# A change to a kernel

A Trainium2 kernel in raw Bass. Each change is traced through the code before it is run; then its result is given, and at the end why.

## The inputs

From the reference program:

~~~python
D_MODEL = 1024
BATCH = 1
SEQ = 4096
DEPTH = 1
CHUNK = 64
N_MIXERS = 4
HEAD_DIM = 64
W_MIX = D_MODEL
N_HEADS = W_MIX // HEAD_DIM
N_KV_HEADS = 4
KV_W = N_KV_HEADS * HEAD_DIM
SWA_WINDOW = 128
SWA_PREV_CHUNKS = SWA_WINDOW // CHUNK - 1
CHUNK_PREV = 8
REL_CLIP = 128
CONV_WIDTH = 3
N_MEM = 256
MEM_HEADS = 4
MEM_HEAD_DIM = 128
MEM_W = MEM_HEADS * MEM_HEAD_DIM
BRANCH_W = W_MIX + MEM_W
DECAY_LORA = 64
ICLR_LORA = 64
RWKV_HEADS = N_HEADS
RWKV_HEAD_DIM = HEAD_DIM
GN_EPS = 64e-5
NORM_EPS = 1e-6
NEG_INF = -1e30
P_A = 3 * W_MIX
P_B = W_MIX + 2 * KV_W
P_C = 3 * W_MIX
P_D = 3 * W_MIX + DECAY_LORA + ICLR_LORA
P_MIX = (P_A, P_B, P_C, P_D)
kernel_name = 'interleaved_chunk_causal_hybrid_trunk'
_drawn_inputs = setup_inputs
def setup_inputs(seed: int = 0) -> dict:
    key = jax.random.key(seed)
    ks = jax.random.split(key, 26)
    f32 = jnp.float32
    def nrm(k, shape, scale):
        return jax.random.normal(k, shape, f32) * scale
    n_a, n_b, n_c, n_d = _n_of(0), _n_of(1), _n_of(2), _n_of(3)
    extra = BRANCH_W + MEM_W
    return {
        'x': nrm(ks[0], (BATCH, SEQ, D_MODEL), 1.0),
        'mem': nrm(ks[1], (BATCH, N_MEM, D_MODEL), 1.0),
        'pre_norm': 1.0 + nrm(ks[2], (DEPTH, D_MODEL), 0.1),
        'post_norm': 1.0 + nrm(ks[3], (DEPTH, D_MODEL), 0.1),
        'mem_norm': 1.0 + nrm(ks[4], (DEPTH, D_MODEL), 0.1),
        'w_mem_kv': nrm(ks[5], (DEPTH, D_MODEL, 2 * MEM_W), D_MODEL ** -0.5),
        'w_out': nrm(ks[6], (DEPTH, BRANCH_W, D_MODEL), BRANCH_W ** -0.5),
        'w_in_a': nrm(ks[7], (n_a, D_MODEL, P_A + extra), D_MODEL ** -0.5),
        'conv_a': nrm(ks[8], (n_a, CONV_WIDTH, W_MIX), CONV_WIDTH ** -0.5),
        'w_in_b': nrm(ks[9], (n_b, D_MODEL, P_B + extra), D_MODEL ** -0.5),
        'sinks_b': nrm(ks[10], (n_b, N_HEADS), 1.0),
        'w_in_c': nrm(ks[11], (n_c, D_MODEL, P_C + extra), D_MODEL ** -0.5),
        'relbias_c': nrm(ks[12], (n_c, N_HEADS, 2 * REL_CLIP + 1), 0.5),
        'w_in_d': nrm(ks[13], (n_d, D_MODEL, P_D + extra), D_MODEL ** -0.5),
        'mu_d': jax.random.uniform(ks[14], (n_d, P_D), f32, 0.0, 1.0),
        'w0_d': jax.random.uniform(ks[15], (n_d, W_MIX), f32, -2.0, 4.0),
        'w2_d': nrm(ks[16], (n_d, DECAY_LORA, W_MIX), DECAY_LORA ** -0.5),
        'a0_d': nrm(ks[17], (n_d, W_MIX), 0.5),
        'a2_d': nrm(ks[18], (n_d, ICLR_LORA, W_MIX), ICLR_LORA ** -0.5),
        'kk_d': 0.85 + nrm(ks[19], (n_d, W_MIX), 0.1),
        'ka_d': 1.0 + nrm(ks[20], (n_d, W_MIX), 0.1),
        'rk_d': nrm(ks[21], (n_d, W_MIX), 0.1),
        'lnw_d': 1.0 + nrm(ks[22], (n_d, W_MIX), 0.1),
        'lnb_d': nrm(ks[23], (n_d, W_MIX), 0.02),
    }
def setup_inputs(seed=0):
    import zlib
    import numpy as np
    out = dict(_drawn_inputs(seed))
    spreads = {}
    factors = {'mem_norm': 7.083}
    for name, (base, spread) in spreads.items():
        noise = np.random.default_rng([zlib.crc32(name.encode()), seed]).standard_normal(out[name].shape)
        drawn = base * np.exp(spread * noise) if base else spread * noise
        out[name] = __import__('jax').numpy.asarray(drawn.astype(out[name].dtype))
    for name, factor in factors.items():
        out[name] = (out[name] * factor).astype(out[name].dtype)
    return out
~~~

## The kernel

This version passes the check below. Parts that the changes do not touch are left out, as marked.

~~~python
from contextlib import ExitStack
import concourse.bass as bass
from concourse import mybir
P = 128
D = 1024
SEQ = 4096
T = 512
NT = SEQ // T
SUB = T // P
KT = D // P
HK = KT // 2
CONV = 3
HALO = CONV - 1
MH = 4
HD = 128
NM = 256
MT = NM // P
BR = D + MH * HD
BT = BR // P
HALF = 512
EPS = 1e-6
SCALE = HD ** -0.5
MACROS = NT // 2
PAIRS = 20
PRODUCTS = 7
ALL_PAIRS = MACROS * PAIRS
STEPS = PAIRS * PRODUCTS
DIRECT = 2
UNITS0 = (PAIRS - DIRECT) * PRODUCTS
KINDS = ["m", "m"] + ["c", "u", "b", "g"] * 4 + ["q", "q"]
FIRST_C, FIRST_Q = 2, 18
LAST_ROWS = list(range(18, PAIRS)) + list(range(18))
SECOND_ROWS = list(range(DIRECT, 18)) + list(range(DIRECT)) + list(range(18, PAIRS))
LATE = [PAIRS + SECOND_ROWS.index(n) for n in range(DIRECT)]
LATE_RAW_AT = 96
WARM = (26, 14)
R1, R5, R6, R3, R7, R2, R4, M0, M1 = range(PRODUCTS + 2)
SLOTS = 4
CHUNKS = 6
UNIT = 2 * HALF
X_AFTER = {2: 0, 3: 2, 4: 1, 5: 3}
OUT = MACROS
OUT_PAIRS = NT * SUB // 2
LAST_PAIR = ALL_PAIRS + OUT_PAIRS - 1
FIRST_ORDER = [R1, R5, R6, R3, R7, R2, R4, M0, M1]
OUT_ORDER = [R1, R5, R6, R3, M0, R7, R2, M1, R4]
OUT_STEPS = [(ALL_PAIRS + j, r) for j in range(OUT_PAIRS) for r in (OUT_ORDER if j else FIRST_ORDER)]
OUT_X_AT = {122: R1, 123: R5, 124: R6, 125: R3}
SUMS_MACRO = MACROS - 2
# ... lines 50 to 55 stand in the diff
SCORE_AT = [34 + 79 * n // (HEADS - 1) for n in range(HEADS)]
TURN_AT = [s + 3 for s in SCORE_AT]
WEIGH_AT = [s + 4 for s in SCORE_AT]
ORDER = [(p, r) for p in range(DIRECT, ALL_PAIRS) for r in range(PRODUCTS)]
UNIT_OF = {}
KV_UNIT = {}
for _p, _r in ORDER:
    UNIT_OF[_p, _r] = len(UNIT_OF) + len(KV_UNIT)
    _s = (_p - (MACROS - 1) * PAIRS) * PRODUCTS + _r
    if _s in KV_AT:
        for _h in range(2):
            KV_UNIT[KV_AT.index(_s), _h] = len(UNIT_OF) + len(KV_UNIT)
FIRST_OUT = len(UNIT_OF) + len(KV_UNIT)
for _p, _r in OUT_STEPS:
    UNIT_OF[_p, _r] = len(UNIT_OF) + len(KV_UNIT)
ALL_UNITS = len(UNIT_OF) + len(KV_UNIT)
BUILT = {u: n for n, u in enumerate(sorted([u for (p, r), u in UNIT_OF.items() if p < PAIRS or p in LATE or p >= ALL_PAIRS]
                                           + list(KV_UNIT.values())))}
LOADS = {}
for _u in range(ALL_UNITS):
    if _u not in BUILT:
        LOADS[_u] = sum(1 for v in LOADS if v % SLOTS == _u % SLOTS) + 1
KEPT = {u for (p, r), u in UNIT_OF.items() if p < PAIRS or p in LATE}
def kept_to(u):
    return sum(v in KEPT for v in range(u % SLOTS, u + 1, SLOTS))
X11, X21, X22, X12, G0, G1 = range(6)
FIRST_UNITS = [(p, x) for x in (X11, X21, X12, X22) for p in range(DIRECT)]
FIRST_PLACES = [0, 1, 3, 4, 2, 5, 6, 7]
FIRST = FIRST_UNITS + [(p, x) for half in ((X11, X21), (X12, X22)) for p in range(DIRECT) for x in half]
PLACE, TIMES, WAS = {}, {}, {}
for _i, _p in enumerate(list(range(PAIRS)) + LATE + list(range(ALL_PAIRS, ALL_PAIRS + OUT_PAIRS))):
    for _x in (X11, X21, X22, X12) if _p < ALL_PAIRS else (X11, X21, X22, X12, G0, G1):
        if _p < DIRECT:
            _n = FIRST_PLACES[FIRST_UNITS.index((_p, _x))]
        elif _p < ALL_PAIRS:
            _n = (0, 1, 3, 4, 2, 5)[(4 * (_i - DIRECT) + _x) % CHUNKS]
        elif _x in (X22, G0, G1):
            _n = (2, 4, 5)[((X22, G0, G1).index(_x) + _p) % 3]
        else:
            _n = {X11: 0, X21: 1, X12: 3}[_x]
        _before = [k for k in PLACE if PLACE[k] == _n]
        PLACE[_p, _x], TIMES[_p, _x] = _n, len(_before) + 1
        if _before:
            WAS[_p, _x] = _before[-1]
def row_of(p):
    return {1: SECOND_ROWS, MACROS - 1: LAST_ROWS}.get(p // PAIRS, range(PAIRS))[p % PAIRS]
# ... lines 102 to 105 left out
def built_pair(p):
    if p < PAIRS:
        return p - DIRECT
    return PAIRS - DIRECT + (LATE.index(p) if p in LATE else DIRECT + p - ALL_PAIRS)
# ... lines 110 to 113 left out
def hop_count(m, r):
    return (R2, M0, R3, R5, R6, R7, R4).index(r) + 1 if m == 0 else m * PRODUCTS + r + 1
def trunk(nc, x, x_t, mem, mem_x, in_gains, post_g, conv, w_in, w_kv, w_conv, w_mem, out):
# ... lines 117 to 121 left out
    with ExitStack() as ctx:
# ... lines 123 to 170 left out
        mem_in = at("mem_in", X_AT, [KT, NM])
        mem_hi = at("mem_hi", X_AT + 8 * KB, [KT, NM], f32r)
        mem_lo = at("mem_lo", X_AT + 16 * KB, [KT, NM], f32r)
        raw_kv = [raws[:, 0:2, :], raws[:, 2:4, :]]
        out_sums = raws[:, 0:4, :]
        k_hi = at("k_hi", X_AT, [MH, NM], f32r)
        k_lo = at("k_lo", X_AT + 4 * KB, [MH, NM], f32r)
        probs = at("probs", X_AT + 8 * KB, [2, SUB, NM])
# ... lines 179 to 198 left out
        rs_kept = nc.dram_tensor("rs_kept", [NT + 1, T], f32, kind="Internal").ap()
        spread_rs = [psum[:, 4, :], psum[:, 5, :]]
        kv_out = psum[:, 5, 0:NM]
# ... lines 202 to 208 left out
        mem_kept = nc.dram_tensor("mem_kept", [NT * SUB, P, MH, P], f32, kind="Internal").ap()
        q_kept = nc.dram_tensor("q_kept", [MACROS, MH, 2, P, T], f32, kind="Internal").ap()
        m_kept = nc.dram_tensor("m_kept", [MACROS, MH, 2, P, T], f32, kind="Internal").ap()
        sums_kept = nc.dram_tensor("sums_kept", [4, P, HK, HALF], f32, kind="Internal").ap()
        g_kept = nc.dram_tensor("g_kept", [NT * SUB, 2, P, HK, P], f32, kind="Internal").ap()
# ... lines 214 to 317 left out
        def raw_used(eng, p, x):
            if p < DIRECT:
                eng.wait_ge(first_unit_lo, FIRST_UNITS.index((p, x)) + 1)
# ... lines 321 to 330 left out
        def mix_free(eng, p):
            if p == ALL_PAIRS:
                eng.wait_ge(g_kept_dma, 32 * 4 * MACROS)
# ... lines 334 to 341 left out
            return hop_hi[:, slot, x, :], hop_lo[:, slot, x, :]
        def first_output(n):
            p, x = FIRST[(4 if n < 4 else 8) + n]
            f, t = int(x == X22), n // 4
            return p, f, t, psum[:, (6 + f if p == 0 else 4 + f) if t else p + 2 * f, :]
        TEMP = {R3: u2[:], R7: p5[:], R2: s1[:]}
        def temp(p, r):
            return TEMP[r]
        def silu_count(p, r):
            if p < DIRECT:
                return (6, 8)[p]
            return 4 * count("mg", p) + ORDER_OF[r]
        OF = {R3: 1, R7: 3, R2: 0, R4: 2}
        ORDER_OF = {R3: 1, R7: 2, R2: 3, R4: 4}
        def temp_free(eng, p, r):
            kind = kind_of(p)
            if kind in "qcy":
                eng.wait_ge({R3: c12_done, R7: c22_done, R2: c11_done}[r], seven_to(p))
            elif kind == "m":
                eng.wait_ge(silu_done, silu_count(p, r))
            else:
                eng.wait_ge({"u": z_done, "b": b_used, "g": gated}[kind], 4 * conv_group(p) + ORDER_OF[r])
        def sums_before(p, r):
            return 4 * built_pair(p) + min(r, 4)
        def conv_group(p):
            return (p // PAIRS) * 4 + (row_of(p) - FIRST_C) // 4
        def zb_free(eng, p):
            m = p // PAIRS
            if kind_of(p) == "q":
                if row_of(p) > FIRST_Q:
                    eng.wait_ge(q_kept_dma, 16 * (2 * m + 1))
                elif m < MACROS - 1:
                    eng.wait_ge(tap0_done, 4 * 4 * (m + 1))
                    eng.wait_ge(halo_out, 2 * 4 * (m + 1))
                else:
                    eng.wait_ge(q_kept_dma, 16 * 2 * m)
            elif row_of(p) > FIRST_C:
                eng.wait_ge(tap0_done, 4 * conv_group(p))
                eng.wait_ge(halo_out, 2 * conv_group(p))
            elif m:
                eng.wait_ge(q_kept_dma, 16 * count("q", p))
            else:
                eng.wait_ge(m_kept_dma, 16 * 2)
# ... lines 385 to 391 stand in the diff
            if tile == NT:
                return mem_x.rearrange("(p c) d -> p c d", c=NM // P)[:, c, :]
            return x[tile * T:(tile + 1) * T, :].rearrange("(p c) d -> p c d", c=SUB)[:, c, :]
        @block.sync
        def _(sp):
            def load_raw(p, x):
                if (p, x) in WAS:
                    raw_used(sp, *WAS[p, x])
                if p < ALL_PAIRS:
                    src = w_in[row_of(p), x]
                else:
                    sub = 2 * (p - ALL_PAIRS) + (x in (X21, X22, G1))
                    if x in (G0, G1):
                        for h in range(2):
                            sp.wait_ge(mem_kept_dma[h], 16 * MH // 2 * (sub // SUB + 1))
                        src = flat(mem_kept[sub])
                    else:
                        sp.wait_ge(g_kept_dma, 32 * 4 * (sub // (2 * SUB) + 1))
                        src = flat(g_kept[sub, 1 * (x in (X22, X12))])
                sp.dma_start(raw(p, x), src).then_inc(raw_dma[PLACE[p, x]], 16)
            def load_x(n, m):
                tile, half = n % 2, n // 2
                sp.dma_start(x_in[:, tile, half * HK:(half + 1) * HK, :],
                             x_t[2 * m + tile][:, half * HK:(half + 1) * HK, :]).then_inc(x_dma[n], 16)
            def load_out(r):
                src = {R1: w_conv[0, :, 0:HK, :], R2: w_conv[0, :, HK:, :], R3: w_conv[1, :, HK:, :],
                       R7: sums_kept[0], R4: sums_kept[1], R5: sums_kept[2], R6: sums_kept[3]}[r]
                sp.dma_start(OUT_OF[r], src).then_inc(x_dma[OUT_LOAD[r][0]], 16)
            def load_unit(p, r):
                u = UNIT_OF[p, r]
                slot = u % SLOTS
                sp.wait_ge(unit_done, u - SLOTS + 1)
                if u - SLOTS in KEPT:
                    sp.wait_ge(slot_kept[slot], 16 * kept_to(u - SLOTS))
                sp.dma_start(flat(slots[:, slot, :, :].bitcast(f32)),
                             w_split[row_of(p) * PRODUCTS + r]).then_inc(slot_dma[slot], 16)
            def keep_unit(p, r):
                u = UNIT_OF[p, r]
                slot = u % SLOTS
                sp.wait_ge(w_lo, BUILT[u] + 1)
                sp.dma_start(w_split[row_of(p) * PRODUCTS + r],
                             flat(slots[:, slot, :, :].bitcast(f32))).then_inc(slot_kept[slot], 16)
            def load_first_rows(tile):
# ... lines 435 to 481 left out
            for m in range(1, MACROS):
                for i in range(PAIRS):
                    p = m * PAIRS + i
                    for r in range(PRODUCTS):
# ... lines 486 to 499 left out
                        if m + 1 < MACROS:
# ... lines 501 to 510 left out
                        if now in KV_AT and KV_AT.index(now) + 2 < KV_BLOCKS:
                            load_kv(KV_AT.index(now) + 2)
# ... lines 513 to 531 left out
                            for x in (X11, X21, X22, X12, G0, G1):
                                load_raw(ALL_PAIRS, x)
                    if i in X_AFTER and m + 1 < MACROS:
                        sp.wait_ge(hop_lo_done, (m + 1) * PRODUCTS)
                        load_x(X_AFTER[i], m + 1)
            sp.wait_ge(hop_lo_done, OUT * PRODUCTS + R6 + 1)
            load_out(R4)
            sp.wait_ge(tap0_done, 4 * 4 * MACROS)
            sp.wait_ge(halo_out, 2 * 4 * MACROS)
            sp.dma_start(w_raw[:], w_mem[0]).then_inc(w_mem_dma[0], 16)
            sp.wait_ge(hop_lo_done, OUT * PRODUCTS + R3 + 1)
            sp.dma_start(Y22, w_mem[1]).then_inc(w_mem_dma[1], 16)
            for p in range(ALL_PAIRS + 1, LAST_PAIR + 1):
                for x in (X11, X21, X22, X12, G0, G1):
                    load_raw(p, x)
            n = NT * SUB - 1
            for half in range(2):
                part = slice(half * HALF, (half + 1) * HALF)
                sp.wait_ge(y_final, n + half + 1)
                sp.dma_start(out[n * P:(n + 1) * P, part], x_res[n % XP][:, part]).then_inc(out_last, 16)
            sp.wait_ge(out_last, 32)
        @block.gpsimd
        def _(pool):
            pool.dma_start(gains[:], in_gains).then_inc(small_dma, 16)
            pool.dma_start(conv_w[:], conv).then_inc(small_dma, 16)
            pool.memset(ones[:], 1.0).then_inc(consts_set, 1)
            pool.memset(eps[:], EPS).then_inc(consts_set, 1)
            pool.memset(z_halo[:], 0.0).then_inc(consts_set, 1)
            pool.memset(ident[:], 0.0).then_inc(consts_set, 1)
            pool.wait_ge(consts_set, 4)
            pool.affine_select(out=ident[:], in_=ident[:], compare_op=ALU.not_equal, fill=1.0, base=0,
                               pattern=[[-1, P]], channel_multiplier=1).then_inc(consts_set, 1)
            def load_row(tile, c):
                if tile == 2 and c == 0:
                    pool.wait_ge(first_unit_lo, len(FIRST_UNITS))
                pool.wait_ge(squared, SUB * tile + c)
                pool.dma_start(row[:], rows_of(tile, c)).then_inc(row_dma, 16)
            def spread_wide(tile, n=T):
                pool.wait_ge(rs_done, tile + 1)
                pool.dma_start(rs_kept[tile, 0:n].rearrange("(p c) -> p c", p=P), tok_rs[:, tile % 2, 0:n // P]).then_inc(rs_out_dma, 16)
                pool.wait_ge(rs_out_dma, 16 * (tile - 1))
                pool.wait_ge(normed, KT * tile)
                pool.dma_start(rs_wide[:, 0:n], rs_kept[tile, 0:n].partition_broadcast(P)).then_inc(rs_wide_dma, 16)
# ... lines 575 to 589 stand in the diff
                m, i, kind = p // PAIRS, row_of(p), kind_of(p)
                if kind == "q":
                    pool.wait_ge(c12_done, seven_to(p))
                    pool.wait_ge(c22_done, seven_to(p))
                    pool.wait_ge(c11_done, seven_to(p))
                    pool.wait_ge(copied, count("qcy", p) + 1)
                    pool.dma_start(kept_as(q_kept, m, i - FIRST_Q), zb[:, :, HALO:]).then_inc(q_kept_dma, 16)
                if kind == "m":
                    pool.wait_ge(silu_done, silu_count(p, R4))
                    pool.dma_start(kept_as(m_kept, m, i), zb[:, :, HALO:] if p == 1 else mix[:]).then_inc(m_kept_dma, 16)
                if kind == "g":
                    group = (i - FIRST_C) // 4
                    pool.wait_ge(gated, 4 * (count("g", p) + 1))
                    for f in range(2):
                        pool.dma_start(g_kept[2 * SUB * m:2 * SUB * (m + 1), group // 2, :, group % 2 * 2 + f, :].rearrange("s p n -> p s n"),
                                       flat(mix[:, 2 * f:2 * f + 2, :]).rearrange("p (s n) -> p s n", n=P)).then_inc(g_kept_dma, 16)
            def keep_gated(n):
                t, h = divmod(n, MH)
                pool.wait_ge(mem_gated, n + 1)
                pool.dma_start(mem_kept[t * SUB:(t + 1) * SUB, :, h, :].rearrange("s p n -> p s n"),
                               gated_mem[:, n % 2, :].rearrange("p (s n) -> p s n", n=P)).then_inc(mem_kept_dma[n % 2], 16)
            def out_sums_in(k):
                if k:
                    pool.wait_ge(sums_kept_dma, 16 * k)
                for tile in range(2):
                    pool.dma_start(out_sums[:, 2 * tile:2 * tile + 2, :], w_conv[tile, :, k:KT:HK, :]).then_inc(out_raw_dma, 16)
            def out_sums_out(k):
                pool.wait_ge(out_sum_done, 4 * (k + 1))
                pool.dma_start(sums_kept[:, :, k, :].rearrange("s p n -> p s n"), out_sums).then_inc(sums_kept_dma, 16)
            for p in range((MACROS - 1) * PAIRS):
                m, i = divmod(p, PAIRS)
                for step in range(PRODUCTS * i, PRODUCTS * (i + 1)):
                    rows(m, step)
                keep(p)
                if m == SUMS_MACRO and i in SUMS_AFTER:
                    k = SUMS_AFTER.index(i)
                    if k == 0:
                        pool.wait_ge(w_lo, BUILT[UNIT_OF[LATE[-1], R4]] + 1)
                    if k:
                        out_sums_out(k - 1)
                    if k < HK:
# ... lines 631 to 640 stand in the diff
                    if step == WEIGH_AT[n] + 1:
                        keep_gated(n)
            keep(ALL_PAIRS - 1)
            def load_residual(n):
                if n >= XP:
                    pool.wait_ge(out_dma[n % XP], 16 * (n // XP))
                pool.dma_start(x_res[n % XP], x[n * P:(n + 1) * P, :]).then_inc(x_res_dma[n % XP], 16)
            for h in range(2):
                pool.wait_ge(mem_kept_dma[h], 16 * HEADS // 2)
            pool.dma_start(post_gain[:], post_g).then_inc(post_dma, 16)
            pool.wait_ge(w_mem_lo, 1)
            load_residual(0)
            load_residual(1)
            for n in range(NT * SUB - 1):
                if n + 2 < NT * SUB:
                    load_residual(n + 2)
                pool.wait_ge(y_final, n + 1)
                pool.dma_start(out[n * P:(n + 1) * P, :], x_res[n % XP]).then_inc(out_dma[n % XP], 16)
            for n in range(XP):
                pool.wait_ge(out_dma[n], 16 * len(range(n, NT * SUB - 1, XP)))
        @block.scalar
        def _(act):
            def square(tile, c):
                if tile < 2:
                    src = first_rows[:, tile, c, :]
                    act.wait_ge(first_row_dma[tile][c], 16)
                else:
                    src = row[:]
                    act.wait_ge(row_dma, 16 * (SUB * (tile - 2) + c + 1))
                    act.wait_ge(sd_done, tile - 1)
                nc.scalar.activation(src, src, ACT.Square, accum_out=tok_sq[:, tile % 2, c:c + 1]).then_inc(squared, 1)
            def root(tile, n=T):
                act.wait_ge(squared, SUB * tile + n // P)
                if tile >= 2:
                    act.wait_ge(rs_done, tile - 1)
                nc.scalar.activation(tok_sd[:, tile % 2, 0:n // P], tok_sq[:, tile % 2, 0:n // P], ACT.Sqrt,
                                     scale=1.0 / D, bias=eps[:]).then_inc(sd_done, 1)
            def build_hi(u, src):
                slot = u % SLOTS
                if u >= SLOTS:
                    act.wait_ge(unit_done, u - SLOTS + 1)
                    if u - SLOTS in KEPT:
                        act.wait_ge(slot_kept[slot], 16 * kept_to(u - SLOTS))
# ... lines 684 to 690 left out
            def ahead(m, step):
# ... lines 692 to 694 left out
                elif m == MACROS - 1 and n >= STEPS:
# ... lines 696 to 751 left out
                            act.wait_ge(g_kept_dma, 32 * count("g", p))
                    if r == R4:
                        if kind == "g" and conv_group(p):
                            act.wait_ge(gated, 4 * conv_group(p))
                        dst, src = (st[:] if kind == "g" else mix[:, OF[r], :]), a
                    else:
                        act.wait_ge({R3: c12_done, R7: c22_done, R2: c11_done}[r], seven_to(p))
                        src = temp(p, r)
                        dst = src if kind == "g" else mix[:, OF[r], :]
                    nc.scalar.activation(dst, src, ACT.Silu).then_inc(silu_done, 1)
            def keys_values(b):
                act.wait_ge(unit_done, KV_UNIT[b, 1] + 1)
                if b < MH:
                    nc.scalar.activation(k_hi[:, b, :], kv_out, ACT.Copy).then_inc(kv_hi_done, 1)
                elif b == KV_BLOCKS - 1:
                    nc.scalar.activation(flat(v_hi[:]), flat(v_out), ACT.Copy).then_inc(kv_hi_done, 1)
            def query(n):
                act.wait_ge(q_dma[n % 2], 16 * (n // 2 + 1))
                if n:
                    act.wait_ge(scores_done, n)
                nc.scalar.activation(q_hi[:], q_raw[n % 2], ACT.Copy).then_inc(q_hi_done, 1)
            def soften(n):
                act.wait_ge(nmax_done, n + 1)
                if n >= 2:
                    act.wait_ge(turned_done, n - 1)
                for s in range(SUB):
                    nc.scalar.activation(probs[:, n % 2, s, :], scores[:, s, :], ACT.Exp, scale=SCALE, bias=nmax[:, s:s + 1],
                                         accum_out=rsum[:, s:s + 1]).then_inc(exp_done, 1)
            def turned(n):
                act.wait_ge(turned_done, n + 1)
                if n:
                    act.wait_ge(pv_done, n)
                for a in range(MT):
                    nc.scalar.activation(pt_hi[:, a, :], probs_t[:, a, :], ACT.Copy).then_inc(pt_hi_done, 1)
            def attention(step):
                if step == SCORE_AT[0] - 1:
                    query(0)
                for n in range(HEADS):
                    if step == TURN_AT[n] + 1:
                        turned(n)
                for n in range(HEADS):
                    if step == SCORE_AT[n] + 1:
                        if n + 1 < HEADS:
# ... lines 795 to 802 stand in the diff
                if step + 1 in KV_AT:
                    for half in range(2):
                        kv_hi(KV_AT.index(step + 1), half)
            def first_units_hi(x):
                for p in range(DIRECT):
                    raw_landed(act, p, x)
                    nc.scalar.activation(first_unit(p, x)[0], raw(p, x), ACT.Copy).then_inc(first_unit_hi, 1)
            def first_outputs(n):
                p, f, t, bank = first_output(n)
                act.wait_ge(first_done, (5 if n < 4 else 9) + n)
                dst = mix[:, 2 * f + t, :] if p == 0 else zb[:, 2 * f + t, HALO:]
                nc.scalar.activation(dst, bank, ACT.Silu).then_inc(silu_done, 1)
            act.wait_ge(consts_set, 5)
            nc.scalar.activation(ysd[:, 0:1], eps[:], ACT.Sqrt)
            for c in range(SUB):
                square(0, c)
            root(0)
            first_units_hi(X11)
            for half in range(2):
                two = slice(2 * half, 2 * half + 2)
                act.wait_ge(normed, 2 * half + 2)
                nc.scalar.activation(hop_hi[:, R1, two, :], Y11[:, two, :], ACT.Copy).then_inc(first_hop_hi, 1)
            first_units_hi(X21)
            for c in range(SUB):
                square(1, c)
            root(1)
            first_units_hi(X12)
            operand_hi(0, R2)
            first_units_hi(X22)
            act.wait_ge(normed, normed_for(0, "12"))
            nc.scalar.activation(hop_hi[:, R6, :, :], Y12, ACT.Copy).then_inc(hop_hi_done, 1)
            operand_hi(0, R3)
            for n in range(4):
                first_outputs(n)
            operand_hi(0, R5)
            unit_hi(DIRECT, R1)
            unit_hi(DIRECT, R5)
            operand_hi(0, R6)
            unit_hi(DIRECT, R6)
            unit_hi(DIRECT, R3)
            first_outputs(4)
            first_outputs(5)
            operand_hi(0, R7)
            first_outputs(6)
            first_outputs(7)
            operand_hi(0, R4)
            for p in range(DIRECT, ALL_PAIRS):
                m, i = divmod(p, PAIRS)
                for r in range(PRODUCTS):
                    step = i * PRODUCTS + r
# ... lines 853 to 860 stand in the diff
                    if i == PAIRS - 1 and m + 1 < OUT and r in (R1, R5, R3, R7, R4):
                        operand_hi(m + 1, {R1: R1, R5: R5, R3: R6, R7: R3, R4: R7}[r])
                    if i == PAIRS - 1 and m + 1 == OUT and r != R4:
                        operand_hi(OUT, r)
                    if m and step == R1:
                        operand_hi(m, R2)
                    if m and step == R6:
                        operand_hi(m, R4)
# ... lines 869 to 878 stand in the diff
                p = ALL_PAIRS + n // 2
                if n == 0:
                    act.wait_ge(mem_gated, HEADS)
                if n % 2 == 0:
                    act.wait_ge(c12_done, seven_to(p))
                    act.wait_ge(c11_done, seven_to(p))
                else:
                    act.wait_ge(copied, count("qcy", p) + 1)
                    act.wait_ge(c22_full, p - ALL_PAIRS + 1)
                if n >= 2:
                    act.wait_ge(ysd_done, n - 1)
                nc.scalar.activation(flat(junk), flat(mix[:, n % 2 * 2:n % 2 * 2 + 2, :]), ACT.Square,
                                     accum_out=ysq[:, n % 2, 0:1]).then_inc(ysq_done, 1)
                act.wait_ge(ysq_done, n + 1)
                if n >= 2:
                    act.wait_ge(yrs_done, n - 1)
                nc.scalar.activation(ysd[:, n % 2:n % 2 + 1], ysq[:, n % 2, 0:1], ACT.Sqrt, scale=1.0 / D,
                                     bias=eps[:]).then_inc(ysd_done, 1)
            for n, (p, r) in enumerate(OUT_STEPS):
                if r == R1 and p > ALL_PAIRS:
                    norm_root(2 * (p - ALL_PAIRS) - 1)
                if r == M1:
                    norm_root(2 * (p - ALL_PAIRS))
                if r in (R1, R5, R6):
                    evacuate(p, r)
                if UNIT_OF[p, r] == done_with(p, R4) and p < LAST_PAIR:
                    evacuate(p, R4)
                ahead(OUT, n)
                if n == 0:
                    operand_hi(OUT, R4)
                if n == 2:
                    act.wait_ge(w_mem_dma[0], 16)
                    act.wait_ge(hop_lo_done, OUT * PRODUCTS + R7 + 1)
                    nc.scalar.activation(WM_HI[0], w_raw[:], ACT.Copy).then_inc(w_mem_hi, 1)
                if n == 3:
                    act.wait_ge(w_mem_dma[1], 16)
                    act.wait_ge(hop_lo_done, OUT * PRODUCTS + R2 + 1)
                    nc.scalar.activation(WM_HI[1], Y22, ACT.Copy).then_inc(w_mem_hi, 1)
            act.wait_ge(c22_full, OUT_PAIRS)
            act.wait_ge(ysd_done, NT * SUB - 2)
            nc.scalar.activation(junk[:, 0, :], mix[:, 3, :], ACT.Square, accum_out=ysq[:, 1, 0:1]).then_inc(ysq_done, 1)
            act.wait_ge(unit_done, ALL_UNITS)
            nc.scalar.activation(junk[:, 1, :], bank_a[LAST_PAIR % 2], ACT.Square,
                                 accum_out=ysq[:, 1, 1:2]).then_inc(ysq_done, 1)
            act.wait_ge(ysq_done, NT * SUB + 1)
            act.wait_ge(bias_done, 1)
            act.wait_ge(yrs_done, NT * SUB - 2)
            nc.scalar.activation(ysd[:, 1:2], ysq[:, 1, 1:2], ACT.Sqrt, scale=1.0 / D, bias=y_bias[:]).then_inc(ysd_done, 1)
        @block.vector
        def _(dve):
            def inverse(tile, n=T):
                dve.wait_ge(sd_done, tile + 1)
                if tile >= 4:
                    dve.wait_ge(rs_out_dma, 16 * (tile - 3))
                rs = tok_rs[:, tile % 2, :]
                nc.vector.reciprocal(rs[:, 0:n // P], tok_sd[:, tile % 2, 0:n // P]).then_inc(rs_done, 1)
                if tile >= 2:
                    return
                dve.wait_ge(rs_done, tile + 1)
                for c in range(n // P):
                    nc.vector.tensor_scalar(diag_of(tile)[:, c * P:(c + 1) * P], ident[:], rs[:, c:c + 1], None,
                                            ALU.mult).then_inc(diag_done, 1)
# ... lines 941 to 1005 left out
            def ahead(m, step):
# ... lines 1007 to 1009 left out
                elif m == MACROS - 1 and n >= STEPS:
# ... lines 1011 to 1144 left out
            def memory(p, r, step):
                if 13 <= step < 15:
                    dve.wait_ge(rs_wide_dma, 16 * (NT - 1))
                    dve.wait_ge(mem_dma, 16)
                    for k in range(HK * (step - 13), HK * (step - 13) + HK):
                        y = mem_in[:, k, :]
                        nc.vector.scalar_tensor_tensor(out=y, in0=y, scalar=gains[:, 1, k:k + 1], in1=rs_wide[:, 0:NM],
# ... lines 1152 to 1156 left out
                if step + 1 in KV_AT:
                    for half in range(2):
                        kv_lo(KV_AT.index(step + 1), half)
            dve.wait_ge(small_dma, 32)
            dve.wait_ge(consts_set, 5)
            def first_units_lo(x):
                for p in range(DIRECT):
                    hi, lo = first_unit(p, x)
                    dve.wait_ge(first_unit_hi, FIRST_UNITS.index((p, x)) + 1)
                    nc.vector.tensor_tensor(lo, raw(p, x), hi.bitcast(f32), ALU.subtract).then_inc(first_unit_lo, 1)
            inverse(0)
            first_units_lo(X11)
            for k in range(HK):
                if k == 0:
                    dve.wait_ge(x_dma[0], 16)
                norm(0, k)
            for half in range(2):
                two = slice(2 * half, 2 * half + 2)
                dve.wait_ge(first_hop_hi, half + 1)
                nc.vector.tensor_tensor(hop_lo[:, R1, two, :], Y11[:, two, :], hop_hi[:, R1, two, :].bitcast(f32),
                                        ALU.subtract).then_inc(first_hop_lo, 1)
            first_units_lo(X21)
            dve.wait_ge(x_dma[2], 16)
            for k in range(HK, KT):
                norm(0, k)
            inverse(1)
            first_units_lo(X12)
            operand_lo(0, R2)
            first_units_lo(X22)
            dve.wait_ge(x_dma[1], 16)
            dve.wait_ge(x_dma[3], 16)
            for k in range(KT):
                norm(1, k)
            dve.wait_ge(hop_hi_done, hop_count(0, M0))
            nc.vector.tensor_tensor(hop_lo[:, R6, :, :], Y12, hop_hi[:, R6, :, :].bitcast(f32),
                                    ALU.subtract).then_inc(hop_lo_done, 1)
            operand_lo(0, R3)
            token_sum(0, 0)
            build(DIRECT, R1)
            operand_lo(0, R5)
            token_sum(0, 1)
            build(DIRECT, R5)
            token_sum(0, 2)
            operand_lo(0, R6)
            build(DIRECT, R6)
            build(DIRECT, R3)
            token_sum(0, 3)
            operand_lo(0, R7)
            operand_lo(0, R4)
            for p in range(DIRECT, ALL_PAIRS):
                m, i = divmod(p, PAIRS)
                kind = kind_of(p)
                for r in range(PRODUCTS):
                    step = i * PRODUCTS + r
# ... lines 1211 to 1218 stand in the diff
                    if r == R1 and p and kind_of(p - 1) == "g":
                        use(p - 1, R4)
                    if kind in "ub":
                        if r in (R3, R7, R2, R4):
                            use(p, r)
                    if kind == "g" and r in (R7, R2, R4):
                        use(p, {R7: R3, R2: R7, R4: R2}[r])
                    if kind == "u" and r == R4:
                        convolve(p, 0)
                    if kind == "b" and r in (R1, R5, R6):
                        convolve(p, r - R1 + 1)
                    ahead(m, step)
                    if m == SUMS_MACRO:
                        for k, first in enumerate(SUMS_AT):
                            if first <= step < first + 4:
                                out_sum(k, step - first)
                    if i == PAIRS - 1 and m + 1 == OUT and r in (R5, R6, R3, R2, R4):
                        operand_lo(OUT, {R5: R1, R6: R5, R3: R6, R2: R3, R4: R7}[r])
                    if i == PAIRS - 1 and m + 1 < OUT:
                        if r in (R5, R6, R7, R2):
                            operand_lo(m + 1, {R5: R1, R6: R5, R7: R6, R2: R3}[r])
                        if r in (R6, R7):
                            token_sum(m + 1, {R6: 1, R7: 2}[r])
                    if m and step == R1:
                        operand_lo(m, R7)
                    if m and step == R5:
                        operand_lo(m, R2)
                        token_sum(m, 3)
                    if m and step == R3:
                        operand_lo(m, R4)
                    if m + 1 < MACROS:
                        for half, (squares, roots, norms) in enumerate(prefetch_steps(m)):
# ... lines 1251 to 1256 stand in the diff
                            token_sum(m + 1, 0)
                    if m + 1 == MACROS:
                        memory(p, r, step)
            def finish(n):
                one = slice(n % 2, n % 2 + 1)
                y, row = flat(mix[:, n % 2 * 2:n % 2 * 2 + 2, :]), x_res[n % XP]
                dve.wait_ge(ysd_done, n + 1)
                nc.vector.reciprocal(yrs[:, one], ysd[:, one]).then_inc(yrs_done, 1)
                dve.wait_ge(yrs_done, n + 1)
                if n == 0:
                    dve.wait_ge(post_dma, 16)
                nc.vector.scalar_tensor_tensor(out=y, in0=y, scalar=yrs[:, one], in1=post_gain[:],
                                               op0=ALU.mult, op1=ALU.mult).then_inc(y_scaled, 1)
                dve.wait_ge(x_res_dma[n % XP], 16 * (n // XP + 1))
                dve.wait_ge(y_scaled, n + 1)
                nc.vector.tensor_tensor(row, y, row, ALU.add).then_inc(y_final, 1)
            for n, (p, r) in enumerate(OUT_STEPS):
                j = p - ALL_PAIRS
                if n == 0:
                    use(ALL_PAIRS - 1, R4)
                if n and OUT_STEPS[n - 1][1] == M1 and p < LAST_PAIR:
                    finish(2 * (OUT_STEPS[n - 1][0] - ALL_PAIRS))
                if (p, r) == (LAST_PAIR, M1):
                    add(p, R2)
                    finish(2 * (p - ALL_PAIRS))
                if r == R5 and j:
                    finish(2 * j - 1)
                for output in (R3, R7, R2):
                    if UNIT_OF[p, r] == done_with(p, output) and (p, output) != (LAST_PAIR, R2):
                        add(p, output)
                if r == M1:
                    dve.wait_ge(unit_done, UNIT_OF[p, M1] + 1)
                    dve.wait_ge(c22_done, seven_to(p))
                    nc.vector.tensor_tensor(mix[:, 3, :], bank_m[p % 2], mix[:, 3, :], ALU.add).then_inc(c22_full, 1)
                if n < 2:
                    operand_lo(OUT, (R2, R4)[n])
                ahead(OUT, n)
                if n in (3, 4):
                    half = n - 3
                    dve.wait_ge(w_mem_hi, half + 1)
                    dve.wait_ge(hop_lo_done, (OUT + 1) * PRODUCTS)
                    nc.vector.tensor_tensor(WM_LO[half], (w_raw[:], Y22)[half], WM_HI[half].bitcast(f32),
                                            ALU.subtract).then_inc(w_mem_lo, 1)
            n, row = NT * SUB - 1, x_res[(NT * SUB - 1) % XP]
            dve.wait_ge(c22_full, OUT_PAIRS)
            dve.wait_ge(ysq_done, n + 1)
            nc.vector.tensor_scalar(y_bias[:], ysq[:, 1, 0:1], 1.0 / D, EPS, ALU.mult, ALU.add).then_inc(bias_done, 1)
# ... lines 1304 to 1316 left out
        def _(pe):
# ... lines 1318 to 1467 left out
            for p in range(DIRECT, ALL_PAIRS):
                m, i = divmod(p, PAIRS)
                for r in range(PRODUCTS):
                    step = i * PRODUCTS + r
                    multiply(p, r)
                    if m + 1 == MACROS:
                        if step in KV_AT:
                            keys_values(KV_AT.index(step))
# ... lines 1476 to 1488 left out
def kernel(**inputs):
# ... lines 1490 to 1505 left out
    ins = {
        "x": np.asarray(inputs["x"])[0],
        "x_t": np.asarray(inputs["x"])[0].reshape(NT, T, KT, P).transpose(0, 3, 2, 1),
        "mem": np.asarray(inputs["mem"])[0].reshape(NM, KT, P).transpose(2, 1, 0),
# ... lines 1510 to 1528 left out
~~~

## The check

Each version is built for the chip and then run in the instruction-level simulator with its race detector on. The run must end, and the outputs must be finite and agree with the reference within bounds. A version can fail by a data race, a semaphore race, a deadlock, NaN or inf, wrong values, a read of memory that it has not written, or a refusal by the build. The simulator fills memory that was never written with NaN and refuses most reads of bytes that still belong to an earlier tile.

## Change 1, to the kernel above

~~~diff
--- before.py
+++ after.py
@@ -50,6 +50,7 @@
 SUMS_AFTER = list(range(6, 6 + 2 * HK + 1, 2))
 SUMS_AT = [PRODUCTS * i + 13 for i in SUMS_AFTER[:HK]]
 OUT_RAW_AT = 127
+MEM_SQUARES = (108, 118)
 KV_BLOCKS = 2 * MH
 KV_AT = [18 + 2 * b for b in range(KV_BLOCKS)]
 HEADS = NT * MH
@@ -385,7 +386,7 @@
         def normed_for(m, block):
             return 2 * KT * m + ("11", "21", "12", "22").index(block) * HK + HK
         def prefetch_steps(m):
-            return (41, 52, 63), (69, 80, 91)
+            return ((20, 27, 34, 41), 43, 63), ((54, 60, 66, 72), 74, 91)
         def rows_of(tile, c):
             if tile < 2:
                 return x[tile * T + c * P:tile * T + (c + 1) * P, :]
@@ -575,15 +576,18 @@
             def rows(m, step):
                 for half, (squares, roots, norms) in enumerate(prefetch_steps(m)):
                     tile = 2 * (m + 1) + half
-                    if step == squares - 11:
+                    if step == squares[0] - 6:
                         load_row(tile, 0)
                     for c in range(1, SUB):
-                        if step == squares + 3 * c - 2:
+                        if step == squares[c - 1] + 1:
                             load_row(tile, c)
                     if step == roots + 2:
                         spread_wide(tile)
-                if m == MACROS - 2 and step == 100:
-                    load_row(NT, 0)
+                if m == MACROS - 2:
+                    if step in (MEM_SQUARES[0] - 6, MEM_SQUARES[0] + 1):
+                        load_row(NT, int(step > MEM_SQUARES[0]))
+                    if step == MEM_SQUARES[1] + 3:
+                        spread_wide(NT, NM)
             def kept_as(kept, m, f):
                 return kept[m, 2 * f:2 * f + 2].rearrange("f t p n -> p (f t) n")
             def keep(p):
@@ -631,10 +635,6 @@
                         out_sums_in(k)
             for step in range(PAIRS * PRODUCTS):
                 p, r = divmod(step, PRODUCTS)
-                if step == 2:
-                    load_row(NT, 1)
-                if step == 7:
-                    spread_wide(NT, NM)
                 if r == R5 and p:
                     keep((MACROS - 1) * PAIRS + p - 1)
                 for n in range(HEADS):
@@ -795,8 +795,6 @@
                             query(n + 1)
                         soften(n)
             def memory(p, r, step):
-                if step in (1, 4):
-                    square(NT, step // 4)
                 if step == 15:
                     act.wait_ge(normed, NT * KT + KT)
                     nc.scalar.activation(mem_hi[:], mem_in[:], ACT.Copy).then_inc(mem_hi_done, 1)
@@ -853,8 +851,6 @@
                     if m + 1 == MACROS:
                         if step - 1 in KV_AT:
                             keys_values(KV_AT.index(step - 1))
-                        if step == 5:
-                            root(NT, NM)
                         attention(step)
                     evacuate(p, r)
                     ahead(m, step)
@@ -869,10 +865,15 @@
                     if m + 1 < MACROS:
                         for half, (squares, roots, norms) in enumerate(prefetch_steps(m)):
                             tile = 2 * (m + 1) + half
-                            if step in range(squares, squares + 3 * SUB, 3):
-                                square(tile, (step - squares) // 3)
+                            if step in squares:
+                                square(tile, squares.index(step))
                             if step == roots:
                                 root(tile)
+                        if m == MACROS - 2:
+                            if step in MEM_SQUARES:
+                                square(NT, MEM_SQUARES.index(step))
+                            if step == MEM_SQUARES[1] + 1:
+                                root(NT, NM)
                     else:
                         memory(p, r, step)
             def norm_root(n):
@@ -1211,8 +1212,6 @@
                     if m + 1 == MACROS:
                         if step - 1 in KV_AT:
                             keys_values(KV_AT.index(step - 1))
-                        if step == 6:
-                            inverse(NT, NM)
                         attention(step)
                     if r in (R3, R7, R2):
                         add(p, r)
@@ -1251,6 +1250,8 @@
                             tile = 2 * (m + 1) + half
                             if step == roots + 1:
                                 inverse(tile)
+                        if m == MACROS - 2 and step == MEM_SQUARES[1] + 2:
+                            inverse(NT, NM)
                             if 0 <= step - norms < KT:
                                 norm(tile, step - norms)
                         if step == 99:
~~~

### Trace

1. The diff, hunk by hunk.
- Constant: adds `MEM_SQUARES = (108, 118)`.
- `prefetch_steps`: squares become explicit tuples, roots become 43 and 74, norms stay 63 and 91.
- Pool `rows`: `load_row` steps derive from the tuple. Tile NT's two row loads move to steps 102 and 109 of macro MACROS-2, and `spread_wide(NT, NM)` moves to step 121 (`row`, `row_dma`, `rs_kept`, `rs_wide`).
- Pool, last macro: the old row load at 2 and spread at 7 go.
- Scalar `memory`: the squares at steps 1 and 4 go.
- Scalar loop: `root(NT, NM)` at step 5 goes.
- Scalar prefetch: squares by tuple, memory squares at 108 and 118, root at 119 (`squared`, `sd_done`).
- Vector, last macro: `inverse(NT, NM)` at step 6 goes.
- Vector prefetch: `inverse(NT, NM)` at step 120 is inserted between `inverse(tile)` and the `norm` lines (`rs_done`, `normed`, `x_in`).

2. Sizes: NT = 8, MACROS = 4, PAIRS = 20, PRODUCTS = 7, STEPS = 140, KT = 8, SUB = 4. MACROS - 2 is macro 2, and all new steps (102 to 121) lie below 140, so each is reached.

3. Do the row loads still pair with the squares? In macro 0, tile 2, `load_row(2, 0)` comes at 20 - 6 = 14 and `load_row(2, c)` at squares[c-1] + 1 = 21, 28, 35. Squares come at 20, 27, 34, 41. `load_row` waits `squared >= 4*tile + c`, that is 8, 9, 10, 11, and `square` waits `row_dma >= 16*(4*(tile-2)+c+1)` = 16, 32, 48, 64. Tile 3 loads at 48, 55, 61, 67 against squares 54, 60, 66, 72, so the order of tiles is kept. The single `row` buffer is closed both ways by `squared` and `row_dma`.

4. Memory tile: `load_row(8, 0)` at 102 waits `squared >= 32`, which seven prefetched macro tiles plus the first two bring by step 72 of macro 2. `load_row(8, int(step > 108))` gives c = 0 at 102 and c = 1 at 109. Squares at 108 and 118 wait `row_dma` 16·25 and 16·26, and `sd_done >= 7`. `root(8, 256)` at 119 waits `squared >= 34` and `rs_done >= 7`. These counts match tile 8 as the ninth tile.

5. Memory inverse and spread: `inverse(8, 256)` waits `sd_done >= 9` and `rs_out_dma >= 16*5`. `spread_wide(8, 256)` waits `rs_done >= 9`, `rs_out_dma >= 16*7` and `normed >= 64`. Wide spreads run for tiles 2 to 8, seven of them, so the last brings `rs_wide_dma` to 112, which is what `memory` asks with `16 * (NT - 1)`. On counts alone that holds, provided `normed` reaches 64.

6. Who increments `normed`? In the vector prefetch block the text after the change reads:
`if m == MACROS - 2 and step == MEM_SQUARES[1] + 2:` at the level of the `for`, then `inverse(NT, NM)`, then, one level deeper than that `if`, `if 0 <= step - norms < KT:` with `norm(tile, step - norms)` under it.
The indentation of the two `norm` lines is unchanged, and the first of them (28 spaces) stands the same as `inverse(NT, NM)`. They used to be the tail of the `for half` body. The inserted line at 24 spaces closes that loop, so they now belong to the new `if`. Python accepts this, since both statements stand at equal depth.

7. Does the `norm` call ever run there? The condition requires m = 2 and step = 120. After the loop `norms` holds its last value 91, so step - norms = 29 and `0 <= 29 < 8` is false. For macro 0, steps 63 to 70 (tile 2) and 91 to 98 (tile 3), the enclosing `if` is false. The prefetch therefore calls `norm` zero times for tiles 2 to 7.

8. Could another printed line supply them? The prologue calls `norm(0, k)` for 8 values and `norm(1, k)` for 8 values, so `normed` ends at 16. The memory tile's norms are in `memory` at steps 13 and 14 of macro 3, behind `rs_wide_dma >= 112`. The body of `norm` and some vector helpers are left out, but the calls printed are the ones that the passing version used for tiles 2 to 7.

9. First waiters. Macro 0, pool step 45: `spread_wide(2)` waits `normed >= 8*2 = 16`, which is met. Pool step 76: `spread_wide(3)` waits `normed >= 8*3 = 24`. The count is 16 and nothing raises it, so the pool queue stops there. Later `keep(p)` calls on pool never issue: `q_kept_dma`, `m_kept_dma`, `g_kept_dma` stop as well.

10. Could the vector engine get past this to raise the count later? Its only remaining `normed` producer is macro 3's `memory`, which needs the seventh wide spread from the stopped pool queue. Vector and scalar also depend on pool keeps: `zb_free` waits `q_kept_dma` counts in later macros, and `act.wait_ge(g_kept_dma, 32 * count("g", p))` stands in scalar's gate path. The cycle cannot be broken.

11. Could a race, or a read of wrong data, come before the stop? `rs_wide` is overwritten for tile 3 only after `normed >= 24`, so that write never issues. `row` stays guarded as in step 3. `token_sum(1, 0)` at step 99 could touch un-normalised `x_in`; its waits are left out. Operand reads for the next macro have `normed_for(m, block)` as their threshold, 16·m + 8 at least, which is 24 for macro 1. The left-out bodies do not show a printed unguarded path.

12. Weighing: the moved memory-row work is consistent in counts. The certain fault is the insertion that captures the `norm` lines, leaving `normed` at 16 against a wait for 24 at pool step 76 of macro 0. It holds on every schedule. Wrong values would need the kernel to reach its end, which this wait prevents. The forecast is that the kernel hangs in the first macro, found as a deadlock.

Verdict before the run: it deadlocks (chance of passing: 2 in 100).

### Result

The version deadlocked.

~~~text
DeadlockException: Deadlock detected!
simulate(): machine quiescent with 7 timeline(s) still parked — deadlock:
  Core 0: DVE waits for an instruction of its own.
  Core 0: DVE is stuck at I-6306 (TensorTensor, kernel.py:965): normed (Sem157) is 16 and must be >= 28. DVE I-7721 (TensorScalarPtr, kernel.py:1152) would add 1, but comes 865 instructions after this wait, on the same engine; 7 more instructions would add to it.
  Core 0: ACT is stuck at I-3005 (EventSemaphore, just before kernel.py:684): w_sum (Sem132) is 52 and must be >= 53. DVE I-6317 (TensorTensor, kernel.py:997) would add 1, but comes 6 instructions after I-6306, where DVE is stuck; 91 more instructions would add to it.
  Core 0: SP is stuck at I-426 (DMACopy, kernel.py:433): w_lo (Sem134) is 90 and must be >= 91. DVE I-6308 (TensorTensor, kernel.py:1001) would add 1, but comes 1 instruction after I-6306, where DVE is stuck; 209 more instructions would add to it.
  Core 0: PL is stuck at I-2009 (DMACopy, kernel.py:575): normed (Sem157) is 16 and must be >= 24. DVE I-7721 (TensorScalarPtr, kernel.py:1152) would add 1, but comes 865 instructions after I-6306, where DVE is stuck; 7 more instructions would add to it.
  Core 0: PE is stuck at I-11423 (EventSemaphore, just before kernel.py:1321): w_lo (Sem134) is 90 and must be >= 91. DVE I-6308 (TensorTensor, kernel.py:1001) would add 1, but comes 1 instruction after I-6306, where DVE is stuck; 209 more instructions would add to it.
~~~

## Trying a fix

Steps 6 and 7 found it: `normed` (Sem157) stays 16, below the 28 that DVE I-6306 needs and the 24 that PL I-2009 needs (step 9). A repair must return the `norm` lines to the `for` body; moving `inverse(NT, NM)` below them does that.

~~~diff
--- before.py
+++ after.py
@@ -1251,8 +1251,8 @@
                             if step == roots + 1:
                                 inverse(tile)
+                            if 0 <= step - norms < KT:
+                                norm(tile, step - norms)
                         if m == MACROS - 2 and step == MEM_SQUARES[1] + 2:
                             inverse(NT, NM)
-                            if 0 <= step - norms < KT:
-                                norm(tile, step - norms)
                         if step == 99:
                             token_sum(m + 1, 0)
~~~

Steps 63 to 70 and 91 to 98 again add 8 each to `normed`, so it reaches 64 before `spread_wide(NT, NM)` at step 121 of macro 2. `inverse(NT, NM)` still runs at step 120, after `root` at 119. The remaining risk is the earlier use of `row` and `rs_wide`: their placement is left out, so an overlap could show as a race. The printed counts agree, which makes a pass likely. Chance of passing: 88 in 100.

The patched version passed the check.

The run confirms that moving `inverse(NT, NM)` below the `norm` lines ends the deadlock, and that the feared overlap of `row` or `rs_wide` brought no race in the simulator; that fear rested on left-out lines. The patched version was not run on a chip. The patch cures the fault, adds no wait and gives up no part of the change.

## Why change 1 failed

A wait whose remaining increments all stand behind it on its own in-order engine cannot end. The rule comes from the code and the message. Here the eight increments that remain, those of `memory`, would bring `normed` only to 24, short of 28 wherever they stood. Before the change the `norm` lines were the tail of the `for half` body, so each prefetched tile raised `normed` in time. A chip would hang too, since the built program lacks the increments of tiles 2 to 7 and the Trainium skill's PSUM page calls the Vector queue strict FIFO.

The trace in hindsight. The forecast was right. Steps 6 and 7 decided it by following the indentation and finding no `norm` call for tiles 2 to 7.

Two numbers are false. Step 4 says "seven prefetched macro tiles plus the first two"; six are prefetched, tiles 2 to 7, and with the first two they give 8·4 = 32. Step 11 says "16·m + 8 at least, which is 24 for macro 1"; `normed_for(1, "11")` is 16 + 4 = 20.

Steps 9 and 10 leave out the wait that held the Vector engine: the message shows it stopped on `normed` directly. Step 11's doubt about `token_sum(1, 0)` rested on left-out lines; the stuck Vector wait is likely in that call, since its threshold equals `normed_for(1, "12")`.

To carry over. When a diff inserts a line into indented Python, re-read the unchanged lines below it for their new parent, then recount any semaphore that they increment against the waits on it.
